# A change to a kernel

A Trainium2 kernel in Tile. Each change is traced through the code before it is run; then its result is given, and at the end why.

## The inputs

From the reference program:

~~~python
D_MODEL = 1024
BATCH = 1
SEQ = 512
DEPTH = 2
N_MIXERS = 2
N_GLA_LAYERS = (DEPTH + 1) // 2
N_SB_LAYERS = DEPTH // 2
D_FF = 2816
EPS = 1e-6
GLA_HEADS = 4
GLA_DK = D_MODEL // 2
GLA_DV = D_MODEL
GLA_HK = GLA_DK // GLA_HEADS
GLA_HV = GLA_DV // GLA_HEADS
GLA_GATE_RANK = 16
GLA_GATE_TAU = 16.0
GLA_CHUNK = 64
GLA_IN_COLS = GLA_DK + GLA_DK + GLA_DV + GLA_DV + GLA_GATE_RANK
SB_HEADS = 16
SB_HD = D_MODEL // SB_HEADS
SB_QBLOCK = 128
SB_IN_COLS = 3 * D_MODEL
kernel_name = "hybrid_gla_stickbreaking_macaron"
_drawn_inputs = setup_inputs
def setup_inputs(seed: int = 0) -> dict:
    key = jax.random.key(seed)
    ks = jax.random.split(key, 24)
    f32 = jnp.float32
    def nrm(k, shape, fan_in, gain=1.0):
        return jax.random.normal(k, shape, f32) * (gain * fan_in ** -0.5)
    def gain(k, shape):
        return 1.0 + 0.02 * jax.random.normal(k, shape, f32)
    return {
        "x": jax.random.normal(ks[0], (BATCH, SEQ, D_MODEL), f32),
        "ffn1_norm": gain(ks[1], (DEPTH, D_MODEL)),
        "ffn1_w_gate": nrm(ks[2], (DEPTH, D_MODEL, D_FF), D_MODEL),
        "ffn1_w_up": nrm(ks[3], (DEPTH, D_MODEL, D_FF), D_MODEL),
        "ffn1_w_down": nrm(ks[4], (DEPTH, D_FF, D_MODEL), D_FF),
        "mix_norm": gain(ks[5], (DEPTH, D_MODEL)),
        "ffn2_norm": gain(ks[6], (DEPTH, D_MODEL)),
        "ffn2_w_gate": nrm(ks[7], (DEPTH, D_MODEL, D_FF), D_MODEL),
        "ffn2_w_up": nrm(ks[8], (DEPTH, D_MODEL, D_FF), D_MODEL),
        "ffn2_w_down": nrm(ks[9], (DEPTH, D_FF, D_MODEL), D_FF),
        "gla_w_in": nrm(ks[10], (N_GLA_LAYERS, D_MODEL, GLA_IN_COLS), D_MODEL),
        "gla_w_gk2": nrm(ks[11], (N_GLA_LAYERS, GLA_GATE_RANK, GLA_DK), GLA_GATE_RANK),
        "gla_b_gk": 0.1 * jax.random.normal(ks[12], (N_GLA_LAYERS, GLA_DK), f32),
        "gla_o_norm": gain(ks[13], (N_GLA_LAYERS, GLA_HV)),
        "gla_w_out": nrm(ks[14], (N_GLA_LAYERS, GLA_DV, D_MODEL), GLA_DV),
        "sb_w_in": nrm(ks[15], (N_SB_LAYERS, D_MODEL, SB_IN_COLS), D_MODEL),
        "sb_w_out": nrm(ks[16], (N_SB_LAYERS, D_MODEL, D_MODEL), D_MODEL),
        "final_norm": gain(ks[17], (D_MODEL,)),
    }
def setup_inputs(seed=0):
    import zlib
    import numpy as np
    out = dict(_drawn_inputs(seed))
    spreads = {}
    factors = {'ffn1_norm': 3.835, 'ffn2_norm': 5.783, 'gla_o_norm': 15.75, 'final_norm': 8.246}
    for name, (base, spread) in spreads.items():
        noise = np.random.default_rng([zlib.crc32(name.encode()), seed]).standard_normal(out[name].shape)
        drawn = base * np.exp(spread * noise) if base else spread * noise
        out[name] = __import__('jax').numpy.asarray(drawn.astype(out[name].dtype))
    for name, factor in factors.items():
        out[name] = (out[name] * factor).astype(out[name].dtype)
    return out
~~~

## The kernel

This version passes the check below. Parts that the changes do not touch are left out, as marked.

~~~python
from contextlib import ExitStack
import numpy as np
import concourse.bass as bass
import concourse.tile as tile
from concourse import mybir
from concourse.masks import make_identity
from concourse._compat import with_exitstack
F32 = mybir.dt.float32
F32R = mybir.dt.float32r
BF16 = mybir.dt.bfloat16
U8 = mybir.dt.uint8
I32 = mybir.dt.int32
AF = mybir.ActivationFunctionType
ALU = mybir.AluOpType
PSUM = bass.MemoryType.PSUM
P = 128
T = 512
D = 1024
KD = D // P
# ... lines 20 to 26 left out
def decoder(ctx: ExitStack, tc: tile.TileContext, a: dict, out: bass.AP):
# ... lines 28 to 30 left out
    np_ = ctx.enter_context(tc.tile_pool(name="np", bufs=8))
    wp = ctx.enter_context(tc.tile_pool(name="wp", bufs=4))
    sp = ctx.enter_context(tc.tile_pool(name="sp", bufs=1))
    pp = ctx.enter_context(tc.tile_pool(name="pp", bufs=1, space=PSUM))
    banks = {"a": 2, "z": 3, "t": 2, "o": 1}
    order = "aazzztto"
    turn_ = [0]
    def psum(name, tag=None):
        if tag is None:
            tag = order[turn_[0] % 8]
            turn_[0] += 1
        return pp.tile([P, T], F32, tag=tag, bufs=banks[tag], name=name)
# ... lines 43 to 50 left out
    def two(m):
        return m.rearrange("p (h n) -> p n h", h=2)
    def four(m):
        return m.rearrange("p (h t n) -> p t n h", h=2, t=2)
    def pairs(ps):
        return ps.rearrange("p (n h) -> p n h", h=2)
    def quads(ps):
        return ps.rearrange("p (t n h) -> p t n h", t=2, h=2)
    def back_by(ps, u):
        return ps.rearrange("p (m u) -> p u m", u=u)
    def like(x, u):
        return x.rearrange("p (u m) -> p u m", u=u)
    def mm2(ps, l, r, first, last):
        mm(pairs(ps), l, two(r), first, last)
    def mm3(ps, wh, wl, mh, ml, first, last, o=pairs, m=two):
        ps, mh, ml = o(ps), m(mh), m(ml)
# ... lines 67 to 100 left out
    class Feed:
# ... lines 102 to 117 left out
        def step(self, n=1):
            while n > 0:
                if self.cur is None:
                    self.cur = self.start()
                if next(self.cur, self) is self:
                    self.cur = None
                else:
                    n -= 1
# ... lines 126 to 135 left out
    feed = Feed()
# ... lines 137 to 152 left out
    def tok(w, c0, evac, tag=None):
# ... lines 154 to 173 left out
    def back(w, r0, nf, hs, scale, nxt, late=0, tags=(None,) * 8):
# ... lines 175 to 249 left out
    def back_tok(w, r0, nf, hs, done):
# ... lines 251 to 256 left out
        def body(W):
            for i in range(NT):
                for dh in range(2):
                    ps = psum("ps_bt")
                    for f in range(nf):
                        wh, wl = W[dh * (nf // 2) + f // 2]
                        hh, hl = (quads(t)[:, i % 2, :, i // 2] for t in hs[f])
# ... lines 264 to 269 left out
    st = {}
# ... lines 271 to 299 left out
    def rstd(sums, n, more=None):
# ... lines 301 to 304 left out
        y = sp.tile([P, n], F32, tag="r4", bufs=2, name="r4")
# ... lines 306 to 319 left out
        st["sqrt"] = nc.scalar.activation(y, v, AF.Sqrt).ins
        nc.vector.reciprocal(y, y)
        nc.vector.scalar_tensor_tensor(out=q, in0=y, scalar=v, in1=y, op0=ALU.mult, op1=ALU.mult)
        nc.vector.tensor_scalar(out=q, in0=q, scalar1=-0.5 * c, scalar2=1.5 * c, op0=ALU.mult, op1=ALU.add)
        r4 = sp.tile([P, n], F32, tag="r4", bufs=2, name="r4")
        nc.vector.tensor_tensor(out=r4, in0=y, in1=q, op=ALU.mult)
        return r4
    def stats_b(tag=None, turned=False):
        ps = psum("ps_R", tag)
        dgs = sp.tile([P, T], F32, tag="ss", name="dg")
        for i in range(NT):
            dg = dgs[:, i * P : (i + 1) * P]
            nc.vector.tensor_scalar(
                out=dg, in0=ident, scalar1=st["r4"][:, i : i + 1], scalar2=None, op0=ALU.mult
            )
            mm(ps[:, i * P : (i + 1) * P], ones, dg, True, True)
        st["R"] = sp.tile([P, T], F32, tag="sq", name="R")
        nc.vector.tensor_copy(st["R"], ps)
# ... lines 338 to 340 left out
    def two_halves(between=None, n=2):
        feed.finish()
        g = [feed.start() for _ in range(n)]
        for i in range(3):
            for x in g:
                next(x, None)
            if i == 0 and between is not None:
# ... lines 348 to 351 left out
        for evac, ps in deferred:
            evac(ps)
        deferred.clear()
    def exp_ln_tables(after):
        with tc.issue_after(after):
            st["tab"] = nc.scalar.preload_act_table_set("natural_log_exp_and_others").ins
    def act(o, i, fn, **kw):
        with tc.issue_after(st["tab"]):
            st["last"] = nc.scalar.activation(o, i, fn, **kw).ins
    class FFN:
# ... lines 362 to 364 left out
        def __init__(self, wg, wu, wd, gi, nxt, first=False, last=False):
            self.gi, self.normed, self.first = gi, False, first
            self.evac_g_, self.evac_u_ = self.evac_g, lambda ps: self.evac_u(ps, 0)
            if first:
                self.NORMED = 8
            self.defer, self.gates = [], []
            self.lead = []
            self.hs = [[] for _ in self.GROUPS]
# ... lines 373 to 375 left out
            for group, (c0, c1) in enumerate(self.GROUPS):
                slots, put = 2 * (c1 - c0), 0
                for i in range(slots):
                    c, f = c0 + i // 2, i % 2
                    if f == 0:
                        g, u = Chunk(cols(wg, c * 256, 256), KD, 256), Chunk(cols(wu, c * 256, 256), KD, 256)
                    d = self.defer if i == 0 and c == 0 else None
                    f_ = f
                    if first and c == 0:
                        g, u = (Chunk(cols(w, f * P, P), KD, P) for w in (wg, wu))
# ... lines 386 to 390 left out
                    elif c not in self.SEVEN_UP:
                        feat(g, f_, self.evac_g, defer=self.defer if first and i == 1 else d, o=quads, m=four)
                    elif f == 0:
                        feat(g, 0, self.evac_g, o=quads, m=four), feat(g, 1, self.evac_g, o=quads, m=four)
                    if c not in self.SEVEN_UP:
                        feat(u, f_, lambda ps, h=group: self.evac_u(ps, h), defer=d, o=quads, m=four)
                    elif f == 1:
# ... lines 398 to 407 left out
                n = 2 * (c1 - c0)
                end = group + 1 == len(self.GROUPS)
                downs = [(wd, c0 * 256, n, self.hs[group], part, nxt if end else None) for part in range(n)]
            self.count = len(feed.q) - base
            if last:
                back_tok(wd, c0 * 256, n, self.hs[group], nxt)
# ... lines 414 to 417 left out
        def seven(self, ch, group=None):
            H = T // 2
            s12, v = [None], {}
            def sums_12(t):
                s = s12[0] = self.tp.tile([P, KD, P], F32, tag="s", bufs=4, name="s12")
                nc.vector.tensor_tensor(out=s[:, 0:4], in0=t[:, 0:4, P:], in1=t[:, 4:8, P:], op=ALU.add)
                nc.vector.tensor_tensor(out=s[:, 4:8], in0=s[:, 0:4], in1=t[:, 0:4, 0:P], op=ALU.subtract)
                return s
            def sums_34(t):
                s = self.tp.tile([P, KD, P], F32, tag="s", bufs=4, name="s34")
                nc.vector.tensor_tensor(out=s[:, 0:4], in0=t[:, 0:4, 0:P], in1=t[:, 0:4, P:], op=ALU.subtract)
                nc.vector.tensor_tensor(out=s[:, 4:8], in0=t[:, 4:8, 0:P], in1=s12[0][:, 4:8], op=ALU.subtract)
                return s
            def prod(o, w, w0, b, first=True):
                for j in range(4):
                    bh, bl = b(j)
                    wh, wl = w[0][:, w0 + j], w[1][:, w0 + j]
                    for n, (l_, r_) in enumerate(((wh, bh), (wl, bh), (wh, bl))):
                        nc.tensor.matmul(
                            pairs(o), l_, r_, start=first and j + n == 0, stop=j == 3 and n == 2, skip_group_check=True
# ... lines 438 to 442 left out
            def add(o, x, y):
                nc.vector.tensor_tensor(out=o, in0=x, in1=y, op=ALU.add)
            def left(o, w):
                if group is None:
# ... lines 447 to 449 left out
            def rest(o, c):
                if group is None:
                    st["silu"] = nc.scalar.activation(o[:, c:T], o[:, c:T], AF.Silu).ins
                    self.gates.append(o)
# ... lines 454 to 456 left out
            def body_1(W):
                ax, s = W
                v["w"], v["z"], v["q"] = psum("ps_w"), psum("ps_z"), psum("ps_q")
# ... lines 460 to 463 left out
                nc.scalar.copy(v["u2"], w)
                yield
                prod(z, s, 4, lambda j: self.t_half(1, j))
                add(v["u2"], z, v["u2"])
                yield
                prod(q, s, 0, lambda j: self.t_half(0, j))
                v["c5"] = part("c5")
                nc.scalar.copy(v["c5"], q)
                yield
                prod(w, ax, 4, half(4, 0), first=False)
                left(v["o"], w)
                yield
            def body_2(W):
# ... lines 477 to 481 left out
                add(u3, y, v["u2"])
                nc.vector.tensor_tensor(out=o1[:, H:T], in0=u3, in1=v["c5"], op=ALU.add)
                yield
                prod(q, s, 4, half(4, 1), first=False)
                add(o0[:, H:T], q, v["u2"])
                rest(o0, H)
                yield
                o = v["w"][:, H:T]
                prod(o, a22, 0, lambda j: self.t_half(3, j))
                add(o1[:, 0:H], o, u3)
                rest(o1, 0)
                yield
            feed.q.append(Entry([(ch, lambda t: t[:, :, 0:P], KD, P), (ch, sums_12, KD, P)], body_1))
            feed.q.append(Entry([(ch, sums_34, KD, P), (ch, lambda t: t[:, 4:8, P:], 4, P)], body_2))
        def t_half(self, i, j):
            h, l = self.ts[2 * j + i // 2]
            c = slice(i % 2 * 256, i % 2 * 256 + 256)
            return two(h[:, c]), two(l[:, c])
        def scaled(self, k):
            t = self.tp.tile([P, T], F32, tag="t", name="xn")
            g = gT[:, self.gi * KD + k : self.gi * KD + k + 1]
            nc.vector.scalar_tensor_tensor(
                out=t, in0=xs[k], scalar=g, in1=st["R"], op0=ALU.mult, op1=ALU.mult
            )
            return t
        def cut(self, h, l, t):
            nc.scalar.copy(h, t)
            nc.vector.tensor_tensor(out=l, in0=t, in1=h.bitcast(F32), op=ALU.subtract)
            return h, l
        def normed_input(self):
            self.n, self.ts = [None] * KD, [None] * KD
            H = T // 2
            def sub(o, p, q):
                nc.vector.tensor_tensor(out=o, in0=p, in1=q, op=ALU.subtract)
            def piece(j):
                x, y = self.scaled(j), self.scaled(j + 4)
                for k, t in ((j, x), (j + 4, y)):
                    h = self.hp.tile([P, T], F32R, tag="nh", bufs=8, name="nh")
                    l = self.hp.tile([P, T], F32R, tag="nl", bufs=8, name="nl")
# ... lines 521 to 531 left out
        def sums(self):
# ... lines 533 to 536 left out
            return [lambda i=i: piece(i) for i in range(KD)]
        def evac_g(self, ps):
# ... lines 539 to 541 left out
            st["silu"] = nc.scalar.activation(t, ps if self.normed else t, AF.Silu).ins
            self.gates.append(t)
# ... lines 544 to 549 left out
        def close(self, t, group):
            h = self.hp.tile([P, T], F32R, tag="hh", name="hh")
            l = self.hp.tile([P, T], F32R, tag="hl", name="hl")
            self.hs[group].append(self.cut(h, l, t))
        def run(self, between=None):
            with tc.tile_pool(name="hp", bufs=8, reuse_waits="tile") as self.hp, tc.tile_pool(
                name="tp", bufs=5, reuse_waits="tile"
            ) as self.tp:
                st["few"] = self.hp
                new_norm()
                if self.first:
                    with tc.manual_schedule():
                        feed.entries(1)
                        stats_b(turned=True)
                        flush(self.defer)
                else:
                    two_halves(stats_a)
                    stats_b(turned=True)
                    flush(self.defer)
# ... lines 569 to 578 left out
                if between is not None:
# ... lines 580 to 584 left out
    class GLA:
        def __init__(self, w_in, w_gk2, b_gk, og, w_out, nxt):
            self.w_in, self.w_gk2, self.b_gk, self.og = w_in, w_gk2, b_gk, og
            self.defer = []
            self.q, self.k, self.b, self.v = [None] * 4, [None] * 4, [None] * 4, []
            self.gn, self.on, self.hs = [None] * KD, [None] * KD, []
            chunks = [Chunk(cols(w_in, c * 256, 256), KD, 256) for c in range(4)]
            def qk(h):
                feat(chunks[h // 2], h % 2, lambda ps: self.evac_q(h, ps), "a", self.defer if h < 2 else None)
            def kk(h):
                feat(chunks[2 + h // 2], h % 2, lambda ps: self.evac_k(h, ps), "a" if h else "z")
            qk(0), qk(1), kk(0), kk(1), qk(2), qk(3), kk(2), kk(3)
            for c in range(4):
                tok(w_in, 1024 + c * 256, lambda i, ps, c=c: self.evac_v(c, i, ps), "a")
                ch = Chunk(cols(w_in, 2048 + c * 256, 256), KD, 256)
                for f in range(2):
                    feat(ch, f, lambda ps, j=2 * c + f: self.evac_g(j, ps), "a")
            back(w_out, 0, KD, self.hs, 1.0, nxt, late=2, tags=("a", "a", "z", "z", "z", "t", "t", "o"))
        def page(self, name):
            return self.qp.tile([P, T], F32, tag="q", name=name)
        def evac_q(self, h, ps):
            self.q[h] = self.page("q")
            nc.vector.scalar_tensor_tensor(
                out=like(self.q[h], 2),
                in0=back_by(ps, 2),
                scalar=float(P) ** -0.5,
                in1=like(st["R"], 2),
# ... lines 612 to 614 left out
        def evac_k(self, h, ps):
            self.k[h] = self.page("k")
            nc.vector.tensor_tensor(
                out=like(self.k[h], 2), in0=back_by(ps, 2), in1=like(st["R"], 2), op=ALU.mult
            )
        def evac_v(self, c, i, ps):
            nc.scalar.activation(
                like(self.v[i][:, c * 256 : c * 256 + 256], 2),
                back_by(ps, 2),
                AF.Copy,
                scale=st["r4"][:, i : i + 1],
            )
        def evac_g(self, j, ps):
            self.gn[j] = self.gp.tile([P, T], F32, tag="g", name="gn")
            nc.vector.tensor_tensor(
                out=like(self.gn[j], 2), in0=back_by(ps, 2), in1=like(st["R"], 2), op=ALU.mult
# ... lines 631 to 633 left out
            nc.scalar.activation(t, g, AF.Abs)
            act(t, t, AF.Exp, scale=-1.0)
            act(t, t, AF.Ln, bias=1.0)
            nc.vector.scalar_tensor_tensor(out=t, in0=g, scalar=0.0, in1=t, op0=ALU.min, op1=ALU.subtract)
            act(t, t, AF.Exp)
            nc.vector.tensor_tensor(out=g, in0=g, in1=t, op=ALU.mult)
        def gate_weights(self):
            def fold(x, y):
                nc.vector.tensor_tensor(out=x, in0=x, in1=y, op=ALU.add)
            gr = self.ep.tile([P, KD, 16], F32, tag="e", name="gr")
# ... lines 644 to 646 left out
            for u in range(2):
# ... lines 648 to 650 left out
                nc.scalar.copy(gs[:, :, 0:16], r)
                nc.vector.tensor_tensor(
                    out=gs[:, :, 32:48], in0=r, in1=gs[:, :, 0:16].bitcast(F32), op=ALU.subtract
# ... lines 654 to 660 left out
            self.w2 = [self.gp.tile([P, T], F32R, tag="g", name="w2" + t) for t in "hl"]
            nc.scalar.copy(self.w2[0], w2)
            nc.vector.tensor_tensor(
                out=self.w2[1][0:64], in0=w2[0:64], in1=self.w2[0][0:64].bitcast(F32), op=ALU.subtract
# ... lines 665 to 676 left out
            nc.vector.tensor_tensor(out=ey[:, 0:64], in0=ident[:, 0:64], in1=ident[:, 64:P], op=ALU.add)
            self.eye = self.ep.tile([P, 32], F32, tag="eye", bufs=1, name="eye")
            nc.vector.tensor_tensor(out=self.eye, in0=ey[:, 0:32], in1=ey[:, 32:64], op=ALU.add)
# ... lines 680 to 682 left out
        def gate_low(self):
            self.psg = psum("ps_gk", "z")
            for k in range(KD):
                mm(self.psg, self.gs[k], st["h"][k], k == 0, False)
                mm(self.psg, self.gs[k], st["l"][k], False, k == KD - 1)
        def gate_logits(self):
            g, ga, (wh, wl) = self.gf, self.ga, self.w2
            nc.vector.tensor_tensor(out=g[0:48], in0=self.psg[0:48], in1=st["R"][0:48], op=ALU.mult)
            nc.scalar.copy(ga[0:48], g[0:48])
            nc.vector.tensor_tensor(out=ga[64:112], in0=g[0:48], in1=ga[0:48].bitcast(F32), op=ALU.subtract)
            self.la = []
            for i in range(NT):
                ps = psum("ps_z", "z")
                s = slice(i * P, (i + 1) * P)
# ... lines 697 to 699 left out
                nc.scalar.activation(t, ps, AF.Abs)
                act(t, t, AF.Exp, scale=-1.0)
                act(t, t, AF.Ln, bias=1.0)
                nc.vector.scalar_tensor_tensor(
                    out=t, in0=ps, scalar=0.0, in1=t, op0=ALU.min, op1=ALU.subtract
                )
                self.la.append(t)
        def decay(self, h):
            ps = psum("ps_d", "t")
# ... lines 709 to 712 left out
        def levels(self, h):
            q, k, b = self.q[h], self.k[h], self.b[h]
            S = self.S[h] = self.Ss[h % 2]
            def prepare(B):
                def halves(t):
                    r = t.rearrange("p (n two c) -> p n two c", two=2, c=B)
# ... lines 719 to 721 left out
                ref = b0[:, :, B - 1 : B].to_broadcast([P, T // (2 * B), B])
                nc.vector.tensor_tensor(out=e0, in0=ref, in1=b0, op=ALU.subtract)
                nc.vector.tensor_tensor(out=e1, in0=b1, in1=ref, op=ALU.subtract)
                act(e, e, AF.Exp)
# ... lines 726 to 728 left out
            es = []
            for B in LEVELS:
                es.append(prepare(B))
                yield
            yield
            coarse, fine = psum("ps_S", "z"), psum("ps_C", "z")
            def tile_(ps, c0, j, l, r):
                n = 1
                for d in r.shape[1:]:
                    n *= d
                o = ps[j * 32 : j * 32 + 32, c0 : c0 + n]
                if len(r.shape) == 3:
                    o = o.rearrange("p (m c) -> p m c", c=r.shape[2])
                nc.tensor.matmul(o, l, r, start=True, stop=True, skip_group_check=True)
            with tc.manual_schedule(engines={mybir.EngineType.PE}):
                for i in range(NT):
                    c = i * P
                    for j, (li, m, n) in enumerate(((0, 64, 64), (0, 64, 64), (1, 96, 32))):
                        tile_(coarse, (0, 0, T // 2)[j] + i * n, j, es[li][:, c + j * 32 : c + j * 32 + 32], es[li][:, c + m : c + m + n])
                    tile_(coarse, T // 2 + i * 32, 0, es[1][:, c : c + 32], es[1][:, c + 32 : c + 64])
                for i in range(NT):
                    for j in range(NT):
                        c = slice(i * P + j * 32, i * P + j * 32 + 32)
                        tile_(fine, i * 32, j, k[:, c], q[:, c])
                for n, B in enumerate(FINE):
                    for i in range(NT):
                        for j in range(NT):
                            c = slice(i * P + j * 32, i * P + j * 32 + 32)
                            e = es[n + 2][:, c]
                            r = e.rearrange("p (m two c) -> p m two c", two=2, c=B)[:, :, 1, :]
                            tile_(fine, P + n * 64 + i * 16, j, e, r)
            C = self.hp.tile([P, NT, 32], F32, tag="C", bufs=1, name="C")
            nc.vector.tensor_tensor(
                out=C,
                in0=fine[:, 0:P].rearrange("p (n c) -> p n c", n=NT),
                in1=self.eye.unsqueeze(1).to_broadcast([P, NT, 32]),
                op=ALU.mult,
            )
            for n, B in enumerate(FINE):
                nc.vector.copy_predicated(
                    out=C.rearrange("p n (m two c) -> p n m two c", two=2, c=B)[:, :, :, 1, :],
                    mask=self.lvl[:, n * 16 : n * 16 + 16]
                    .rearrange("p (m c) -> p m c", c=B)
                    .unsqueeze(1)
                    .to_broadcast([P, NT, 16 // B, B]),
                    data=fine[:, P + n * 64 : P + n * 64 + 64].rearrange("p (n m c) -> p n m c", n=NT, c=B),
                )
            nc.scalar.copy(S[0:64, :, 64:P], coarse[0:64, 0 : T // 2].rearrange("p (n c) -> p n c", n=NT))
            for m in (0, 64):
                nc.scalar.copy(
# ... lines 779 to 781 left out
            for j in range(NT):
                s = slice(j * 32, j * 32 + 32)
                nc.vector.tensor_copy(S[s, :, s], C[s])
        def output(self, h):
            q, k, b, v, S = self.q[h], self.k[h], self.b[h], self.v, self.S[h]
            hp, ep = self.hp, self.ep
# ... lines 788 to 790 left out
            nc.vector.tensor_tensor(
                out=kd[:, 0:n3].rearrange("p (n s) -> p n s", n=3),
                in0=bl[:, 0:3].to_broadcast([P, 3, P]),
                in1=b[:, 0:n3].rearrange("p (n s) -> p n s", n=3),
                op=ALU.subtract,
            )
            act(kd[:, 0:n3], kd[:, 0:n3], AF.Exp)
            nc.vector.tensor_tensor(out=kd[:, 0:n3], in0=kd[:, 0:n3], in1=k[:, 0:n3], op=ALU.mult)
            eb = hp.tile([P, T], F32, tag="eb", name="eb")
            act(eb, b, AF.Exp)
            el = hp.tile([P, NT], F32, tag="el", name="el")
            act(el, bl.rearrange("p n o -> p (n o)"), AF.Exp)
            nc.vector.tensor_tensor(out=eb, in0=eb, in1=q, op=ALU.mult)
            yield
            ps = psum("ps_kd", "o")
            for i in range(3):
                s = slice(i * P, (i + 1) * P)
                nc.tensor.transpose(ps[:, s], kd[:, s], ident)
            kt = hp.tile([P, n3], F32, tag="kt", name="kt")
            nc.scalar.copy(kt, ps[:, 0:n3])
            yield
            sts = []
            for i in range(3):
                ps = psum("ps_s", "o")
                mm(ps[:, 0:256], kt[:, i * P : (i + 1) * P], v[i][:, h * 256 : h * 256 + 256], True, True)
                s = hp.tile([P, 256], F32, tag="st", bufs=6, name="st")
                if i == 0:
                    nc.vector.tensor_copy(s, ps[:, 0:256])
                else:
                    nc.vector.scalar_tensor_tensor(
                        out=s, in0=sts[-1], scalar=el[:, i : i + 1], in1=ps[:, 0:256], op0=ALU.mult, op1=ALU.add
                    )
                sts.append(s)
                yield
            po = []
            for vb in range(2):
                ps = psum("ps_o", "t")
                c0 = h * 256 + vb * P
                for i in range(NT):
                    s = slice(i * P, (i + 1) * P)
                    mm(ps[:, s], v[i][:, c0 : c0 + P], S[:, i], True, i == 0)
                    if i > 0:
                        mm(ps[:, s], sts[i - 1][:, vb * P : (vb + 1) * P], eb[:, s], False, True)
                po.append(ps)
# ... lines 835 to 838 left out
                else:
                    nc.vector.tensor_tensor(out=sq, in0=sq, in1=t, op=ALU.add)
                yield
            sh, sl = (ep.tile([P, T], F32R, tag="e", name="s" + t) for t in "hl")
            nc.scalar.copy(sh, sq)
            nc.vector.tensor_tensor(out=sl, in0=sq, in1=sh.bitcast(F32), op=ALU.subtract)
            yield
            ps = psum("ps_on", "o")
            mm(ps, self.one, sh, True, False)
            mm(ps, self.one, sl, False, True)
            vv = ep.tile([P, T], F32, tag="e", name="vv")
            nc.vector.tensor_scalar(
                out=vv, in0=ps, scalar1=1.0 / 256, scalar2=EPS, op0=ALU.mult, op1=ALU.add
            )
            y = ep.tile([P, T], F32, tag="y", bufs=2, name="y")
            act(y, vv, AF.Ln)
            act(y, y, AF.Exp, scale=-0.5)
# ... lines 856 to 858 left out
            nc.vector.tensor_scalar(out=vv, in0=vv, scalar1=-0.5, scalar2=1.5, op0=ALU.mult, op1=ALU.add)
            nc.vector.tensor_tensor(out=y, in0=y, in1=vv, op=ALU.mult)
            for vb in range(2):
                j = h * 2 + vb
                t = self.page("on")
                nc.vector.scalar_tensor_tensor(
                    out=t, in0=po[vb], scalar=self.og[:, vb : vb + 1], in1=y, op0=ALU.mult, op1=ALU.mult
                )
                self.on[j] = t
            yield
        def close(self, h):
            for j in (2 * h, 2 * h + 1):
                nc.vector.tensor_tensor(out=self.on[j], in0=self.on[j], in1=self.gn[j], op=ALU.mult)
                hh = self.gp.tile([P, T], F32R, tag="g", name="oh")
                hl = self.qp.tile([P, T], F32R, tag="q", name="ol")
                nc.scalar.copy(hh, self.on[j])
                nc.vector.tensor_tensor(out=hl, in0=self.on[j], in1=hh.bitcast(F32), op=ALU.subtract)
                self.hs.append((hh, hl))
        def run(self):
            with ExitStack() as es:
                self.qp = es.enter_context(tc.tile_pool(name="qp", bufs=12, reuse_waits="tile"))
                self.gp = es.enter_context(tc.tile_pool(name="gp", bufs=8, reuse_waits="tile"))
                vp = es.enter_context(tc.tile_pool(name="vp", bufs=1, reuse_waits="tile"))
                self.hp = es.enter_context(tc.tile_pool(name="hp2", bufs=2, reuse_waits="tile"))
                self.ep = es.enter_context(tc.tile_pool(name="ep", bufs=4, reuse_waits="tile"))
                self.v = [vp.tile([P, D], F32, name=f"v{i}") for i in range(NT)]
                self.S = [None] * 4
                self.Ss = [vp.tile([P, NT, P], F32, name=f"S{i}") for i in range(2)]
                for S in self.Ss:
                    nc.gpsimd.memset(S, 0.0)
                new_norm()
                exp_ln_tables(st["silu"])
                self.gate_weights()
                self.one = vp.tile([P, P], F32R, name="one")
                nc.gpsimd.memset(self.one.bitcast(F32), 1.0)
                two_halves()
                stats_a("t")
                self.gate_low()
                feed.step(1)
                stats_b("t")
                flush(self.defer)
                feed.step(1)
                self.gate_logits()
                feed.entries(1)
                self.decay(0)
                self.decay(1)
                prev = None
                for h in range(4):
                    if h == 1:
                        self.decay(2)
                        self.decay(3)
                    for n, _ in enumerate(self.levels(h)):
                        feed.step(1)
                        if prev is not None and n >= 1:
                            next(prev, None)
                            if n == 4:
                                feed.step(1)
                    if prev is not None:
                        for n, _ in enumerate(prev):
                            if h < 3 or n == 0:
                                feed.step(1)
                        self.close(h - 1)
                    prev = self.output(h)
                while feed.pos < self.end:
                    feed.step(1)
                feed.finish()
                for n, _ in enumerate(prev):
                    if n < 6:
                        feed.step(1)
                self.close(3)
# ... lines 929 to 939 stand in the diff
                    ch = Chunk(cols(w_in, o + p * P, P), KD, P)
# ... lines 941 to 1010 stand in the diff
                        data1=l[:, c][:, ::-1],
                        initial=0.0,
# ... lines 1013 to 1026 stand in the diff
                    for i in range(j, NT):
                        yb, yc = self.BK[i]
                        nc.tensor.transpose(ps[:, c0 : c0 + P], ys[yb][:, yc + j * P : yc + (j + 1) * P], ident)
                        c0 += P
                t = self.hp.tile([P, w], F32, tag=f"w{bk}", name="wt")
                act(t, ps[:, 0:w], AF.Exp)
# ... lines 1033 to 1039 stand in the diff
                for e in range(2):
                    c = (2 * p + e) * 64
                    nc.tensor.matmul(
                        po[e * 64 : e * 64 + 64, j * P : T],
                        self.v[j][:, c : c + 64],
                        self.wt[p, e][bk][:, c0 : c0 + n],
                        start=j == 0,
                        stop=j == 3,
                    )
            h = self.op.tile([P, T], F32R, tag="oh", name="oh")
            l = self.op.tile([P, T], F32R, tag="ol", name="ol")
            nc.scalar.copy(h, po)
            nc.vector.tensor_tensor(out=l, in0=po, in1=h.bitcast(F32), op=ALU.subtract)
            self.hs.append((h, l))
        def run(self):
# ... lines 1055 to 1061 stand in the diff
                self.idb = vp.tile([P, P], BF16, name="idb")
                self.negm = vp.tile([P, P], BF16, name="negm")
                nc.vector.tensor_copy(self.idb, ident)
                nc.gpsimd.dma_start(self.negm, a["c_neg"])
                new_norm()
                exp_ln_tables(st["silu"])
                two_halves()
                stats_a("t")
                feed.step(2)
# ... lines 1071 to 1096 stand in the diff
    def ffn(n, i, gi, nxt, **kw):
        phases.append(FFN(a[f"ffn{n}_w_gate"][i], a[f"ffn{n}_w_up"][i], a[f"ffn{n}_w_down"][i], gi, nxt, **kw))
    xt = {}
    def to_tokens(tp):
        st["tp"] = tp
        fin = st["fin"] = tp.tile([P, D], F32, tag="s", bufs=4, name="fin")
        nc.gpsimd.dma_start(fin, a["final_norm"].partition_broadcast(P))
        for hf in range(2):
            ps = [psum("ps_T") for _ in range(NT)]
            for m in range(4):
                for i in range(NT):
                    nc.tensor.transpose(
                        ps[i][:, m * P : (m + 1) * P], xs[hf * 4 + m][:, i * P : (i + 1) * P], ident
                    )
            for i in range(NT):
                xt[i, hf] = xs[hf * 4 + i]
                nc.scalar.copy(xt[i, hf], ps[i])
    def last(dh, i, ps):
        x = xt[i, dh]
        nc.vector.scalar_tensor_tensor(
            out=like(x, 2), in0=back_by(ps, 2), scalar=0.5, in1=like(x, 2), op0=ALU.mult, op1=ALU.add
        )
        fin = st["fin"]
        sq = st["sq"][:, 2 * i + dh : 2 * i + dh + 1]
        nc.scalar.activation(ps, x, AF.Square, accum_out=sq)
        rows = out[0, i * P : (i + 1) * P]
        if dh == 0:
            st["xf"] = st["tp"].tile([P, T], F32, tag="s", bufs=4, name="xf")
            nc.vector.tensor_tensor(out=st["xf"], in0=x, in1=fin[:, 0:T], op=ALU.mult)
            return
        r = rstd(sq, 1, st["sq"][:, 2 * i : 2 * i + 1])
        nc.vector.scalar_tensor_tensor(out=x, in0=x, scalar=r, in1=fin[:, T:D], op0=ALU.mult, op1=ALU.mult)
        nc.sync.dma_start(rows[:, T:D], x)
        nc.scalar.activation(st["xf"], st["xf"], AF.Copy, scale=r)
        nc.scalar.dma_start(rows[:, 0:T], st["xf"])
    ffn(1, 0, 0, lambda k: prep(k, 2), first=True)
    phases.append(
        GLA(a["gla_w_in"][0], a["gla_w_gk2"][0], a["gla_b_gk"], gT[:, 48:50], a["gla_w_out"][0], lambda k: prep(k, 4))
    )
    phases[-1].end = len(feed.q) - 2
    ffn(2, 0, 4, lambda k: prep(k, 1))
    ffn(1, 1, 1, lambda k: prep(k, 3))
    phases.append(SB(a["sb_w_in"][0], a["sb_w_out"][0], lambda k: prep(k, 5)))
    phases[-1].end = len(feed.q) - 2
    ffn(2, 1, 5, last, last=True)
    with tc.tile_pool(name="ip", bufs=1) as ip, tc.manual_schedule():
        f1 = phases[0]
        lead = f1.lead
        x0, raws = {}, []
        gls = [ip.tile([P, P], F32, name=f"gl{n}") for n in range(2)]
        def rows_of(hf):
            for i in range(NT):
                x0[i, hf] = ip.tile([P, T], F32, name=f"x0_{i}_{hf}")
                nc.sync.dma_start(x0[i, hf], a["x"][0, i * P : (i + 1) * P, hf * T : (hf + 1) * T])
        def first_weights(hf):
            s = slice(hf * 4, hf * 4 + 4)
            for c in lead[:2]:
                if hf == 0:
                    c.t = ip.tile([P, KD, P], F32, tag="raw0", bufs=4, name="raw0")
                nc.sync.dma_start(c.t[:, s], c.src[:, s])
        def gains(n, names):
            row = n * 16
            for nm in names:
                r = a[nm].rearrange("l (k p) -> (l k) p", p=P)
                nc.scalar.dma_start(gls[n][row : row + r.shape[0]], r)
                row += r.shape[0]
# ... lines 1163 to 1176 left out
        W = []
        for _ in range(2):
            W.append(tuple(wp.tile([P, KD, P], F32R, tag="w" + t, bufs=4, name="w" + t) for t in "hl"))
        px = [psum("ps_x", t) for t in "aazz"]
        pg, pu = psum("ps_f", "z"), None
        idle = psum("ps_i", "o")
        sums = [ip.tile([P, NT], F32, name=f"sums{hf}") for hf in range(2)]
        nh, nl = [], []
        def fill(n):
            for _ in range(n):
# ... lines 1187 to 1195 left out
        def high(k):
            nh.append(np_.tile([P, T], F32R, tag="xh", name="xh"))
            nc.scalar.activation(nh[k], px[k], AF.Copy, scale=gT[:, k : k + 1])
        def low(k):
            nl.append(np_.tile([P, T], F32R, tag="xl", name="xl"))
            nc.vector.scalar_tensor_tensor(
                out=nl[k], in0=px[k], scalar=gT[:, k : k + 1], in1=nh[k].bitcast(F32), op0=ALU.mult, op1=ALU.subtract
            )
        def w_high(n, hf):
            s = slice(hf * 4, hf * 4 + 4)
            nc.scalar.copy(W[n][0][:, s], lead[n].t[:, s])
        def w_low(n, hf):
            s = slice(hf * 4, hf * 4 + 4)
            nc.vector.tensor_tensor(
                out=W[n][1][:, s], in0=lead[n].t[:, s], in1=W[n][0][:, s].bitcast(F32), op=ALU.subtract
            )
        def keep(*ks):
            for k in ks:
                if k % 4 < 2:
                    nc.scalar.copy(xs[k], px[k])
                else:
                    nc.vector.tensor_copy(xs[k], px[k])
        def prod(n, k):
            mm3((pg, pu)[n], W[n][0][:, k], W[n][1][:, k], nh[k], nl[k], k == 0, k == KD - 1, quads, four)
# ... lines 1220 to 1222 left out
        ps = psum("ps_g", "t")
# ... lines 1224 to 1237 left out
        px += [psum("ps_x", t) for t in "tt"]
# ... lines 1239 to 1248 left out
        pu = psum("ps_f", "o")
# ... lines 1250 to 1253 left out
        px += [psum("ps_x", t) for t in "aa"]
# ... lines 1255 to 1260 left out
        for k in range(4, KD):
# ... lines 1262 to 1264 left out
        for k in range(4, KD):
            prod(1, k)
        f1.defer += [(f1.evac_g_, pg), (f1.evac_u_, pu)]
# ... lines 1268 to 1270 left out
        ps = psum("ps_g", "z")
# ... lines 1272 to 1274 left out
        st["sums"] = sp.tile([P, NT], F32, tag="rq", bufs=2, name="sums")
        nc.vector.tensor_tensor(out=st["sums"], in0=sums[0], in1=sums[1], op=ALU.add)
# ... lines 1277 to 1279 left out
        feed.pos = 2
# ... lines 1281 to 1298 left out
def kernel(**inputs):
# ... lines 1300 to 1305 left out
    for name, v in host.items():
        arrays[f"in_{name}_dram"] = v
        args[name] = nc.dram_tensor(
            f"in_{name}_dram", v.shape, mybir.dt.from_np(v.dtype), kind="ExternalInput"
# ... lines 1310 to 1315 left out
~~~

## The check

Each version is built for the chip and then run in the instruction-level simulator with its race detector on. The run must end, and the outputs must be finite and agree with the reference within bounds. A version can fail by a data race, a semaphore race, a deadlock, NaN or inf, wrong values, a read of memory that it has not written, or a refusal by the build. The simulator fills memory that was never written with NaN and refuses most reads of bytes that still belong to an earlier tile. Tile gives a tile its slot at its first write; tiles of one tag take their slots in the order in which the code first writes them, while other ready work may be reordered; a deadlock over slots is found when the kernel is built.

## Change 1, to the kernel above

~~~diff
--- before.py
+++ after.py
@@ -929,11 +929,12 @@
                 feed.entries(self.end + 2 - feed.pos)
                 turn_[0] = 0
     class SB:
-        BK = {3: (0, 0), 2: (1, 0), 1: (2, 0), 0: (2, 256)}
-        WID = (512, 384, 384)
+        BK = {3: (0, 0), 2: (1, 0), 0: (1, 384), 1: (2, 0)}
+        WID = (512, 512, 256)
         TW = (512, 512, 256)
+        FEED = ((1, 1, 2, 1, 1),) + ((1, 1, 1, 1, 1),) * 5 + ((1, 1, 1, 1, 0), (1, 1, 1, 1, 1))
         def __init__(self, w_in, w_out, nxt):
-            self.defer, self.qk, self.hs = [], {}, []
+            self.defer, self.q, self.k, self.hs = [], {}, {}, []
             def pair(p):
                 d = self.defer if p == 0 else None
                 for o, evac in ((0, self.evac_q), (D, self.evac_k)):
@@ -941,70 +942,92 @@
                     feat(ch, 0, lambda ps, evac=evac: evac(p, ps), "a", d)
             def vals(c):
                 tok(w_in, 2 * D + c * 256, lambda i, ps: self.evac_v(c, i, ps), "z" if c == 0 else "a")
-            pair(0), vals(0), pair(1), pair(2), vals(1), pair(3), pair(4), vals(2)
-            pair(5), pair(6), vals(3), pair(7)
-            back(w_out, 0, KD, self.hs, 1.0, nxt, late=2, tags=("a", "a", "z", "z", "z", "t", "t", "o"))
+            pair(0), vals(0), pair(1), pair(2), vals(1), pair(3), pair(4), pair(5), vals(2)
+            pair(6), pair(7), vals(3)
+            back(w_out, 0, KD, self.hs, 1.0, nxt, late=2, tags=("a", "z", "z", "z", "t", "t", "o", "a"))
         def evac_v(self, c, i, ps):
-            nc.scalar.activation(
-                like(self.v[i][:, c * 256 : c * 256 + 256], 2),
-                back_by(ps, 2),
-                AF.Copy,
-                scale=st["r4"][:, i : i + 1],
-            )
+            nc.vector.tensor_scalar(
+                out=like(self.v[i][:, c * 256 : c * 256 + 256], 2),
+                in0=back_by(ps, 2),
+                scalar1=st["r4"][:, i : i + 1],
+                scalar2=None,
+                op0=ALU.mult,
+            )
+        def parts(self, t, tag):
+            h, l = (self.qp.tile([P, T], F32R, tag=tag + x, name=tag + x) for x in "hl")
+            nc.scalar.copy(h, t)
+            nc.vector.tensor_tensor(out=l, in0=t, in1=h.bitcast(F32), op=ALU.subtract)
+            return h, l
         def evac_q(self, p, ps):
-            t = self.qp.tile([P, T], F32, tag="n", bufs=2, name="n")
+            t = self.qp.tile([P, T], F32, tag="n", name="n")
             nc.vector.scalar_tensor_tensor(
                 out=like(t, 2), in0=back_by(ps, 2), scalar=0.125, in1=like(st["R"], 2), op0=ALU.mult, op1=ALU.mult
             )
-            for e in range(2):
-                own, oth = slice(e * 64, e * 64 + 64), slice(64 - e * 64, 128 - e * 64)
-                m = self.qp.tile([P, T], F32R, tag="mq", name="mq")
-                nc.scalar.copy(m[own], t[own])
-                nc.vector.tensor_tensor(out=m[oth], in0=t[own], in1=m[own].bitcast(F32), op=ALU.subtract)
-                self.qk[p, e, "q"] = m
+            self.q[p] = self.parts(t, "q")
         def evac_k(self, p, ps):
-            t = self.qp.tile([P, T], F32, tag="n", bufs=2, name="n")
-            nc.vector.tensor_tensor(out=like(t, 2), in0=back_by(ps, 2), in1=like(st["R"], 2), op=ALU.mult)
-            for e in range(2):
-                own, oth = slice(e * 64, e * 64 + 64), slice(64 - e * 64, 128 - e * 64)
-                m = self.qp.tile([P, T], F32R, tag="kh", name="kh")
-                l = self.qp.tile([P, T], F32R, tag="kl", name="kl")
-                nc.scalar.copy(m[own], t[own])
-                nc.vector.tensor_copy(m[oth], t[own])
-                nc.vector.tensor_tensor(out=l[own], in0=t[own], in1=m[own].bitcast(F32), op=ALU.subtract)
-                nc.vector.tensor_copy(l[oth], l[own].bitcast(F32))
-                self.qk[p, e, "k"] = (m, l)
-        def weights_log(self, p, e):
-            m = self.qk[p, e, "q"]
-            kh, kl = self.qk[p, e, "k"]
-            self.ys[p, e] = ys = [None] * 3
-            for bk, tiles in ((1, (2,)), (2, (1, 0)), (0, (3,))):
-                ps = psum("ps_z", "z")
-                w = self.WID[bk]
-                def add(o_, l_, r_, first, last=False):
-                    nc.tensor.matmul(o_, l_, r_, start=first, stop=last, skip_group_check=True)
-                for n_, i in enumerate(tiles):
-                    c0, n = self.BK[i][1], max(2, i + 1) * P
-                    ts_ = slice(i * P, (i + 1) * P)
-                    add(ps[:, c0 : c0 + n], m[:, ts_], kh[:, 0:n], n_ == 0)
-                    add(ps[:, c0 : c0 + n], m[:, ts_], kl[:, 0:n], False)
-                m0 = P if bk == 2 else w - P
-                nb = (w - m0) // P
-                add(
-                    ps[:, m0:w].rearrange("p (n s) -> p n s", n=nb),
-                    self.idb,
-                    self.negm.unsqueeze(1).to_broadcast([P, nb, P]),
-                    False,
-                    True,
-                )
-                r = self.hp.tile([P, w], F32, tag=f"r{bk}", name="r")
-                l = self.hp.tile([P, w], F32, tag=f"l{bk}", bufs=1, name="l")
-                nc.scalar.activation(l, ps[:, 0:w], AF.Abs)
-                act(l, l, AF.Exp, scale=-1.0)
-                act(l, l, AF.Ln, bias=1.0)
+            t = self.qp.tile([P, T], F32, tag="n", name="n")
+            nc.vector.tensor_tensor(
+                out=t.rearrange("p (e h m) -> p e h m", e=2, h=2),
+                in0=ps.rearrange("p (m e h) -> p e h m", e=2, h=2),
+                in1=st["R"].rearrange("p (h m e) -> p e h m", h=2, e=2),
+                op=ALU.mult,
+            )
+            self.k[p] = self.parts(t, "k")
+        def logits(self, p):
+            (qh, ql), (kh, kl) = self.q[p], self.k[p]
+            a, b = [psum("ps_z", "z") for _ in range(2)], [psum("ps_z", t) for t in "zt"]
+            c = psum("ps_z", "t")
+            self.banks = [(a[e], b[e], c[:, e * 256 : e * 256 + 256]) for e in range(2)]
+            def add(o, l, r, first=False):
+                return nc.tensor.matmul(o, l, r, start=first, stop=False, skip_group_check=True).ins
+            with tc.manual_schedule(engines={mybir.EngineType.PE}):
+                for n, both in enumerate(
+                    (
+                        ((0, 1, c, 0, True), (1, 0, b[1], 384, True)),
+                        ((0, 3, a[0], 0, True), (1, 3, a[1], 0, True)),
+                        ((0, 2, b[0], 0, True), (1, 2, b[1], 0, False)),
+                        ((0, 0, b[0], 384, False), (1, 1, c, 256, False)),
+                    )
+                ):
+                    for n_, (x, y) in enumerate(((qh, kh), (ql, kh), (qh, kl))):
+                        for e, i, ps, c0, first in both:
+                            r, w = slice(e * 64, e * 64 + 64), (i + 1) * P
+                            ins = add(
+                                pairs(ps[:, c0 : c0 + w]),
+                                x[r, i * P : i * P + P],
+                                two(y[r])[:, 0 : w // 2],
+                                first and n_ == 0,
+                            )
+                            if (n, e) == (0, 0):
+                                before = ins
+                            elif (n, n_, e) == (3, 0, 1):
+                                tc.add_manual_dep(
+                                    ins,
+                                    before.name,
+                                    mybir.DependencyInfo(mybir.DependencyClass.Sync, mybir.DependencyReason.DATA),
+                                    reason="both heads in one bank",
+                                )
+                diag = [t[:, 384:512].rearrange("p (n s) -> p n s", n=1) for t in a]
+                diag += [t[:, 256:512].rearrange("p (n s) -> p n s", n=2) for t in b]
+                diag.append(c.rearrange("p (n two s) -> p n two s", two=2, s=P)[:, :, 1])
+                for o in diag:
+                    add(o, self.idb, self.negm.unsqueeze(1).to_broadcast([P, o.shape[1], P]))
+        def chain(self, p, e, bk):
+            if bk == 0:
+                self.ys[p, e] = [None] * 3
+            ps, w = self.banks[e][bk], self.WID[bk]
+            r = self.hp.tile([P, w], F32, tag=f"r{bk}", name="r")
+            l = self.hp.tile([P, w], F32, tag=f"l{bk}", bufs=1, name="l")
+            nc.scalar.activation(l, ps[:, 0:w], AF.Abs)
+            act(l, l, AF.Exp, scale=-1.0)
+            act(l, l, AF.Ln, bias=1.0)
+            if bk == 2:
+                nc.vector.tensor_scalar(out=r, in0=ps[:, 0:w], scalar1=0.0, scalar2=None, op0=ALU.max)
+            else:
                 nc.scalar.activation(r, ps[:, 0:w], AF.Relu)
-                for i in tiles:
-                    c = slice(self.BK[i][1], self.BK[i][1] + (i + 1) * P)
+            for i, (b, c0) in self.BK.items():
+                if b == bk:
+                    c = slice(c0, c0 + (i + 1) * P)
                     nc.vector.tensor_tensor_scan(
                         out=l[:, c][:, ::-1],
                         data0=r[:, c][:, ::-1],
@@ -1013,14 +1036,13 @@
                         op0=ALU.add,
                         op1=ALU.add,
                     )
-                nc.vector.tensor_tensor(out=r, in0=ps[:, 0:w], in1=l, op=ALU.subtract)
-                ys[bk] = r
-                yield
+            nc.vector.tensor_tensor(out=r, in0=ps[:, 0:w], in1=l, op=ALU.subtract)
+            self.ys[p, e][bk] = r
         def weights(self, p, e):
             ys = self.ys.pop((p, e))
             self.wt[p, e] = wt = []
             for bk, blocks in ((0, (0,)), (1, (1, 3)), (2, (2,))):
-                ps = psum("ps_T", "t")
+                ps = psum("ps_T", "o")
                 w = self.TW[bk]
                 c0 = 0
                 for j in blocks:
@@ -1033,7 +1055,7 @@
                 wt.append(t)
                 yield
         def values(self, p):
-            po = psum("ps_oT", "o")
+            po = psum("ps_oT", "a")
             for j in range(NT):
                 bk, c0 = ((0, 0), (1, 0), (2, 0), (1, 384))[j]
                 n = T - j * P
@@ -1055,7 +1077,7 @@
             with ExitStack() as es:
                 vp = es.enter_context(tc.tile_pool(name="vp2", bufs=1, reuse_waits="tile"))
                 self.op = es.enter_context(tc.tile_pool(name="op", bufs=8, reuse_waits="tile"))
-                self.qp = es.enter_context(tc.tile_pool(name="qp2", bufs=4, reuse_waits="tile"))
+                self.qp = es.enter_context(tc.tile_pool(name="qp2", bufs=2, reuse_waits="tile"))
                 self.hp = es.enter_context(tc.tile_pool(name="hp3", bufs=2, reuse_waits="tile"))
                 self.v = [vp.tile([P, D], F32, name=f"w{i}") for i in range(NT)]
                 self.ys, self.wt = {}, {}
@@ -1071,26 +1093,32 @@
                 stats_b("t")
                 flush(self.defer)
                 feed.step(4)
-                steps = [3] * 12 + [2, 1, 1, 2, 2]
-                for s in range(17):
-                    p, e = divmod(s, 2)
-                    q, f = divmod(s - 1, 2)
-                    n = steps[s]
-                    if s < 16:
-                        for i, _ in enumerate(self.weights_log(p, e)):
-                            if i == 1:
-                                feed.step(1)
-                                n -= 1
-                    if s > 0:
-                        for i, _ in enumerate(self.weights(q, f)):
-                            if i < 2 and n > 0:
-                                feed.step(1)
-                                n -= 1
-                        feed.step(n)
-                        if f == 1:
-                            self.values(q)
-                    else:
-                        feed.step(n)
+                ahead = None
+                for p, n in enumerate(self.FEED + ((1, 1, 1),)):
+                    last_ = p == len(self.FEED)
+                    if not last_:
+                        self.logits(p)
+                        own = iter([(e, bk) for e in range(2) for bk in range(3)])
+                    for g in range(3):
+                        if not last_:
+                            for e, bk in [next(own) for _ in range((1, 1, 2)[g])]:
+                                self.chain(p, e, bk)
+                        if ahead is not None:
+                            next(ahead)
+                        feed.step(n[g])
+                    if not last_:
+                        self.chain(p, *next(own))
+                    if p > 0:
+                        self.values(p - 1)
+                    if last_:
+                        break
+                    self.chain(p, *next(own))
+                    own = self.weights(p, 0)
+                    for g in range(3):
+                        next(own)
+                        if g < 2:
+                            feed.step(n[3 + g])
+                    ahead = self.weights(p, 1)
                 feed.entries(self.end + 2 - feed.pos)
                 turn_[0] = 0
     phases = []
~~~

### Trace

1. Hunks in order.
   - `BK`, `WID`, `FEED`: query block 0 moves to bank 1 column 384 and block 1 sits alone in bank 2.
   - `__init__`: the pair and vals order changes, and so do the `back` tags.
   - `evac_v`: ScalarE to VectorE.
   - `parts`, `evac_q`, `evac_k`: tags qh, ql, kh, kl, with keys permuted.
   - `logits`: five banks (z, z, z, t, t), K=64 row tiles, a manual dependency, mask matmuls.
   - `chain`: tags r0-2 and l0-2.
   - `weights` moves to "o", `values` to "a", and qp2 to 2 bufs.
   - `run`: a new interleave.

2. Key order. `back_by(ps, 2)` paired with `like(t, 2)` means that PSUM column 2m+u is token u*256+m. In `evac_k`, `in0` column 4m+2e+h is therefore token h*256+2m+e. `R` viewed as `(h m e)` has the same index. The store goes to e*256+h*128+m. In `logits`, `two(y[r])` element (n, h') is stored column h'*256+n and lands in output column 2n+h'. With h'=e and n=h*128+m, that column is h*256+2m+e, the token itself. The prefix `[0 : w // 2]` therefore covers exactly tokens 0 to w-1. Queries stay natural, and `x[r, i*P:...]` takes 64 rows of head e. Both operands start at partition e*64, and the values agree.

3. Accumulation flags. For c, head 0 (i=1, columns 0:256) starts and clears the bank's bits. Head 1 writes 256:512 without start, finds clear bits, and overwrites. For b[1], block 0 at 384 starts, then block 2 at 0:384 does not. For b[0], block 2 starts, then block 0 at 384 does not. a[0] and a[1] each start once. `first and n_ == 0` keeps later products accumulating. The Trainium skill's PSUM page states this rule: one first flag per bank, later groups on disjoint columns. The last flag is never set; that page says it has no effect. These matmuls carry `skip_group_check=True`.

4. Masks. a: 384:512 (block 3, key block 3). b: 256:512, which is block 2's diagonal at 256:384 and block 0 at 384:512. c viewed `(n two s)` with two=1 gives 128:256 and 384:512, block 1's diagonal for both heads. The shapes [P, 1 or 2, P] match the broadcast `negm`. Every diagonal is covered once.

5. Can two row tiles write one bank together? The PSUM page says that different row tiles in one bank and quadrant collide. Trip n=0 pairs c with b[1], n=1 a[0] with a[1], n=2 b[0] with b[1], n=3 b[0] with c. b[0] is only ever head 0, and b[1] only head 1. Bank c is the shared one: head 0 at n=0, head 1 at n=3. `before` ends as head 0's third product, and the `Sync` dependency is hung on head 1's first product in c. The argument order, dependent instruction first and predecessor's name second, is read as `ins` waiting on `before`; the opposite reading would be a cycle. Twelve other matmuls stand between in any case. The masks use all 128 rows and come after the products under `manual_schedule`; the mask of c is issued last.

6. Chain and scan. `BK.items()` with b==bk gives bk 0: block 3 (512 wide); bk 1: block 2 at 0:384 and block 0 at 384:512; bk 2: block 1 at 0:256. Each scan stays within its block. `banks[e][2]` is the 256-wide half of c, so `ps[:, 0:w]` fits. `weights` reads `ys[yb][:, yc + j*P]` through the same BK, for example i=0, j=0 at ys[1] column 384. The VectorE max in bank 2 equals Relu and has one PSUM input.

7. PSUM slots. Logits fill z (3) and t (2). All six chains of pair p are traced in pair p: 1+1+2 in the g loop, then two more. Logits(p+1) therefore finds releasable banks. `weights` holds "o" only until its Exp. `values` takes one "a" and evacuates at once, leaving the other for a feed entry held across a yield.

8. SBUF slots. Could r tags lock? Bufs are 2. chain(p+1, 1, 0) takes the slot of r0 of (p, 1), whose last reader, the third `next(ahead)`, is traced just afterwards in g=2. The Relu must wait for that reader. The reader needs the older r tiles, an "o" bank freed by the preceding Exp, and a w2 slot freed by `values(p-1)`, traced in pair p. None depends on the waiting Relu, and ready work may pass it, so there is a stall but no cycle. l has one buffer, used in sequence. Sizes: r1 grows by 1024 bytes and r2 shrinks by 1024; l1 and l2 balance at 512 each; qp2 falls from 28 KiB to 20 KiB per partition.

9. Feed counts. The bodies of `feat` and `tok` are left out. Taking 2 yields per feat and 4 per tok as an illustration, the six early steps give vals0 and half of pair 1. Trip 0 (6 steps): rest of pair 1, pair 2. Trip 1: vals1 and one step of pair 3. Trip 2: rest of pair 3, pair 4 q. Trip 3: pair 4 k, most of pair 5. Trip 4: one step, vals2. Trip 5: pair 6, one step of pair 7. Trip 6 (4): rest of pair 7, one step of vals3. Trip 7: three steps finish vals3 just before `values(6)`, then two back steps. Last: three back steps. Each pair p+2 is evacuated only after logits(p), which suits 2 slots, and logits(p) always finds q[p] and k[p].

10. Is vals3 written before `values(6)` reads it? Under that count it is, exactly in time, provided that `tok` evacuates before its yield; the lines are hidden, so this stays open. The counts fit every boundary too well to look accidental.

11. Tail. Back's first tag "a" and then z, z, z, t open only after the chains of pair 7. `values(7)` takes the second "a", and the final "a" entry follows its evacuation. `weights(7, 1)` is drained by three `next(ahead)` calls at p=8, then `values(7)` and break. The lazy `ys.pop` at (p, 1) still finds its key, since chains of p+1 write other keys. hs[0..5] exist at trip 7, since `values(5)` ran in trip 6. `next(own)` is called six times before `own` is rebound.

12. Operands. `evac_v` has a [P,1] SBUF scalar and one PSUM input. `evac_k` has one PSUM and one SBUF input in four-dimensional patterns of equal shape. F32R halves are written by `nc.scalar.copy` and a subtract, as in `cut`. No old name (`qk`, `weights_log`) is read afterwards in the class.

13. Forecast: no certain fault was found. The riskiest new access is bank c, written by both heads' row tiles; the `Sync` manual dependency onto head 1's first product closes it. The remaining doubt lies in the feed count before `values(6)` and the direction of that dependency. A pass is expected.

Verdict before the run: it passes the check (chance of passing: 75 in 100).

### Result

The version failed with a data race.

~~~text
PsumBankConflict: PSUM bank conflict (core 0): PE WRITE(ps_z_13535) and the earlier PE WRITE(ps_z_13535) both use PSUM bank 6, partitions 0-31, and nothing orders them: the earlier instruction is PE instruction #8399 and engine PE is only synchronized with PE instructions through #8370. PSUM collision: two Tensor Engine matmuls from different row tiles (stationary operands at SBUF partitions 0 and 64, tiling mode 64x128) write the same PSUM bank quadrant (partitions 0-127 and 0-127) without ordering. The PE array runs different row tiles of one tiling mode concurrently; on trn2 this is NRT error 1004 (PSUM_COLLISION) at 4 or more fp32 columns per matmul and silently wrong sums at 1-2 columns.
Prior Instruction I-13542 :  PE Matmult wait:S[DVE_49]>=1698 out=[dt.float32@ps_z_13535_set:[[512, 128], [1, 256]]] in=[dt.float32r@kl_13440_set:[[512, 64], [1, 128], [256, 2]], dt.float32r@qh_13433_set+128:[[512, 64], [1, 128]]] start_tensor_calc=False stop_tensor_calc=False tile_size=(64, 128) tile_position=(0, 0) 
Current Instruction I-13557 :  PE Matmult out=[dt.float32@ps_z_13535_set+256:[[512, 128], [1, 256]]] in=[dt.float32r@kh_13439_set+32768:[[512, 64], [1, 128], [256, 2]], dt.float32r@qh_13433_set+32896:[[512, 64], [1, 128]]] start_tensor_calc=False stop_tensor_calc=False tile_size=(64, 128) tile_position=(64, 0) 
~~~

## Trying a fix

PE instruction #8399 (I-13542) takes `kl` and `qh` at row 0 and writes columns 0:256 of bank 6: head 0's third product into `c` at n=0. I-13557, at row 64, writes columns 256:512: head 1's first product into `c` at n=3. That is exactly the pair that step 5 held to be closed by `tc.add_manual_dep`. Yet I-13557 carries no wait, and PE is synchronized only through #8370. The `Sync` edge between two PE instructions therefore left only queue order, which does not separate row tiles 0 and 64. The lines that share `c` set the fault off. Six banks would spare the sharing but take one more from the feed or `weights`. A repair can take semaphore order through another engine: a VectorE copy that reads head 0's columns and writes head 1's supplies it. No other bank of the logits mixes heads.

~~~diff
--- before.py
+++ after.py
@@ -993,5 +993,5 @@
                         for e, i, ps, c0, first in both:
                             r, w = slice(e * 64, e * 64 + 64), (i + 1) * P
-                            ins = add(
+                            add(
                                 pairs(ps[:, c0 : c0 + w]),
                                 x[r, i * P : i * P + P],
@@ -999,13 +999,6 @@
                                 first and n_ == 0,
                             )
-                            if (n, e) == (0, 0):
-                                before = ins
-                            elif (n, n_, e) == (3, 0, 1):
-                                tc.add_manual_dep(
-                                    ins,
-                                    before.name,
-                                    mybir.DependencyInfo(mybir.DependencyClass.Sync, mybir.DependencyReason.DATA),
-                                    reason="both heads in one bank",
-                                )
+                    if n == 0:
+                        nc.vector.tensor_copy(c[:, 256:258], c[:, 0:2])
                 diag = [t[:, 384:512].rearrange("p (n s) -> p n s", n=1) for t in a]
                 diag += [t[:, 256:512].rearrange("p (n s) -> p n s", n=2) for t in b]
~~~

The copy must wait for head 0's last product in `c`, and head 1's first product must wait for the copy, since their columns overlap. VectorE leaves the written bits clear, so that product overwrites the two copied columns. No space is added. The risks are a VectorE link inside a `manual_schedule` block for PE, a complaint about full-row masks after row tiles, and the feed count before `values(6)`, which the first fault may have hidden. A pass is more likely than not. Chance of passing: 77 in 100.

The patched version passed the check.

The run confirms that the copy orders the two heads' products in `c`, and that neither the feed counts nor the remaining accesses fail the check; the patched version was not run on a chip. The patch cures the fault and keeps all of the change but the manual edge. It costs one small VectorE copy in each of the eight pairs, and ties PE's fourth group of products to VectorE's queue.

## Why change 1 failed

The message says that row tiles of one tiling mode run concurrently, and the Trainium skill's PSUM page leaves their synchronisation on a shared bank to software; Tile adds only queue order between two TensorE accesses. Before the change, `weights_log` multiplied full 128-partition operands, `m[:, ts_]` against `kh[:, 0:n]`, so one row tile filled each bank. Whether these two products, with fourteen matmuls between them, would overlap on a chip was not run and is unsettled.

The trace in hindsight. Step 5 went wrong. It found the right pair and the right rule, then closed it with "the `Sync` dependency is hung on head 1's first product in c". It assumed that a manual edge between two PE instructions becomes a semaphore wait. The printed call shows only a recorded edge with both ends on PE, and no second engine appears in those lines.

"Twelve other matmuls stand between in any case" is a miscount: 1 + 6 + 6 + 1 = 14. It also leaned on issue distance, which is not ordering across row tiles. Step 13 repeated the closure, and placed the remaining doubt in the feed count and the direction of the edge. The patched version leaves the feed counts as they were and passes.

Steps 2 to 4 and the byte counts of step 8 hold on recount.

To carry over. When a change splits matmuls into row tiles of one tiling mode that write the same quadrant of one PSUM bank, look for a completion wait between the tiles, such as a dependency through another engine, or an explicit drain, or give each row tile its own bank; a manual edge between two PE instructions did not give a wait here.
